# A change to a kernel

A Trainium2 kernel in Tile. Each change is traced through the code before it is run; then its result is given, and at the end why.

## The inputs

From the reference program:

~~~python
D_MODEL = 1024
BATCH = 1
SEQ = 512
DEPTH = 2
GRID_W = 64
CTX_LEN = 256
HEAD_DIM = 64
MIX_WIDTH = 1024
N_MOD = 9
FFN_HIDDEN = 2816
NORM_EPS = 1e-6
FOURIER_GROUPS = 4
FOURIER_WIDTH = FOURIER_GROUPS * HEAD_DIM
GLA_HEADS = 6
GLA_DK = 64
GLA_DV = 128
GLA_GATE_RANK = 16
GLA_TAU = 16.0
GLA_CHUNK = 64
CONV_GROUPS = 4
CONV_WIDTH = CONV_GROUPS * HEAD_DIM
CONV_TAPS = 3
DIFF_HEADS = 6
DIFF_DV = 2 * HEAD_DIM
Q_BLOCK = 128
ROPE_THETA = 10000.0
ROPE_AXIS_DIM = HEAD_DIM // 2
N_EVEN = (DEPTH + 1) // 2
N_ODD = DEPTH // 2
EVEN_SPLITS = (FOURIER_WIDTH, GLA_HEADS * GLA_DK, GLA_HEADS * GLA_DK, GLA_HEADS * GLA_DV, GLA_HEADS * GLA_DV, GLA_GATE_RANK, GLA_GATE_RANK)
EVEN_IN = sum(EVEN_SPLITS)
ODD_SPLITS = (CONV_WIDTH, CONV_WIDTH, CONV_WIDTH, DIFF_HEADS * 2 * HEAD_DIM, DIFF_HEADS * 2 * HEAD_DIM, DIFF_HEADS * DIFF_DV)
ODD_IN = sum(ODD_SPLITS)
kernel_name = 'hybrid_fnet_gla_shortconv_diffattn_prefix_dit'
~~~

The reference program's inputs, by name, type and shape:

~~~text
x: float32 [1, 512, 1024]
c: float32 [1, 1024]
ctx: float32 [1, 256, 1024]
c_ctx: float32 [1024]
ada_w: float32 [2, 1024, 9216]
ada_b: float32 [2, 9216]
norm_ffn1: float32 [2, 1024]
norm_mix: float32 [2, 1024]
norm_ffn2: float32 [2, 1024]
ffn1_w_in: float32 [2, 1024, 5632]
ffn1_w_out: float32 [2, 2816, 1024]
ffn2_w_in: float32 [2, 1024, 5632]
ffn2_w_out: float32 [2, 2816, 1024]
mix_w_out: float32 [2, 1024, 1024]
even_w_in: float32 [1, 1024, 2592]
gla_gate_w: float32 [1, 2, 16, 384]
gla_gate_b: float32 [1, 2, 384]
gla_norm: float32 [1, 128]
odd_w_in: float32 [1, 1024, 3072]
conv_w: float32 [1, 3, 256]
conv_b: float32 [1, 256]
lambda_q1: float32 [1, 64]
lambda_k1: float32 [1, 64]
lambda_q2: float32 [1, 64]
lambda_k2: float32 [1, 64]
diff_norm: float32 [1, 128]
final_norm: float32 [1024]
~~~

## The kernel

This version passes the check below. Parts that the changes do not touch are left out, as marked.

~~~python
import math
from contextlib import ExitStack
import numpy as np
import concourse.bass as bass
import concourse.tile as tile
from concourse import bass_utils, mybir
from concourse._compat import with_exitstack
F32 = mybir.dt.float32
F32R = mybir.dt.float32r
AF = mybir.ActivationFunctionType
ALU = mybir.AluOpType
AX = mybir.AxisListType
P = 128
D = 1024
NK = D // P
LAT = 512
CTX = 256
T = LAT + CTX
NT = T // P
HID = 2816
NF = HID // P
EPS = 1e-6
LAM_INIT = 0.8 - 0.6 * math.exp(-0.3)
TAU = 16.0
HD = 64
CB = 130
LATP = (0, LAT, 0)
CTXP = (LAT, CTX, 1)
PARTS = (LATP, CTXP)
QPARTS = ((0, 256, 0), (256, 256, 0), (512, 256, 1))
NSLOT = 36
NRAW = 3
NWSP = 10
GROUPS = ((0, 6), (6, 12), (12, 18), (18, 22))
PV_NORM = 0
PV_FINAL = 48
PV_GLA = 56
PV_DIFF = 57
PV_CW = 58
PV_CB = 64
PV_ADAB = 66
PV_COND = PV_ADAB + 144
PV_N = PV_COND + 16
CS_ID = 0
CS_MEAN = 128
CS_SEL = 256
CS_N = 288
GC_TF = 0
GC_TB = CB
GC_MF = 2 * CB
GC_MK = GC_MF + 256
GC_DFT = GC_MK + 256
GC_N = GC_DFT + 256
@with_exitstack
def tile_hybrid_backbone(ctx, tc, xT, pvec, lamv, cst, gcst, rope, dft, gwb, condr, ada_w, ada_t,
# ... lines 56 to 58 left out
    const = ctx.enter_context(tc.tile_pool(name="const", bufs=1))
    slots = ctx.enter_context(tc.tile_pool(name="slots", bufs=NSLOT))
    wraw = ctx.enter_context(tc.tile_pool(name="wraw", bufs=NRAW))
    wsp = ctx.enter_context(tc.tile_pool(name="wsp", bufs=NWSP))
    sm = ctx.enter_context(tc.tile_pool(name="sm", bufs=4))
    psum = {}
    def ps2():
        return psum["two"].tile([P, 1024], F32, name="ps2", tag="ps2")
    def ps1():
        return psum["one"].tile([P, 512], F32, name="ps1", tag="ps1")
    def open_psum(stack, n2, n1):
        psum["two"] = stack.enter_context(tc.tile_pool(name="pp", bufs=n2, space=bass.MemoryType.PSUM))
        psum["one"] = stack.enter_context(tc.tile_pool(name="p1", bufs=n1, space=bass.MemoryType.PSUM))
    def slot(n=T, dt=F32):
        t = slots.tile([P, T], dt, name="sl", tag="sl")
        return t[:, :n]
    def rslot(n=T):
        return slot(n, F32R)
    mm = nc.tensor.matmul
    def f(ap):
        return ap.bitcast(F32)
    def mm3(o, wh, wl, xh, xl, start, stop):
        mm(o, wh, xl, start=start, stop=False)
        mm(o, wl, xh, start=False, stop=False)
        mm(o, wh, xh, start=False, stop=stop)
    def split(src, hi, lo, eng=nc.vector):
        nc.scalar.copy(out=hi, in_=src)
        eng.tensor_tensor(out=lo, in0=src, in1=f(hi), op=ALU.subtract)
    def raw_tile():
        return wraw.tile([P, 1024], F32, name="wraw", tag="wraw")
    def wload(src, n=1024, eng=nc.vector):
        raw = raw_tile()
        dst = raw[:, :n]
        if len(src.shape) == 3:
            dst = dst.rearrange("p (a b) -> p a b", a=src.shape[1])
        nc.sync.dma_start(out=dst, in_=src)
        hi = wsp.tile([P, 1024], F32R, name="wh", tag="w")
        lo = wsp.tile([P, 1024], F32R, name="wl", tag="w")
        split(raw[:, :n], hi[:, :n], lo[:, :n], eng)
        return hi, lo
    pv = const.tile([P, PV_N], F32, name="pv")
    nc.scalar.dma_start(out=pv, in_=pvec)
    h = [const.tile([P, T], F32, name=f"h{k}") for k in range(NK)]
    cs = const.tile([P, CS_N], F32, name="cs")
# ... lines 103 to 105 left out
    ident = cs[:, CS_ID:CS_ID + P]
    meanm = cs[:, CS_MEAN:CS_MEAN + P]
    sel = cs[:, CS_SEL:CS_SEL + 32]
    eps = const.tile([P, 1], F32, name="eps")
    nc.vector.memset(eps, EPS)
    condp = const.tile([P, NK, 32], F32, name="condp")
# ... lines 112 to 114 left out
    mods = [const.tile([P, 72, 2], F32, name=f"mods{i}") for i in range(2)]
    amul = [const.tile([P, 3, NK, 2], F32, name=f"amul{i}") for i in range(2)]
    ada_late = []
    bc = {}
    def open_ada(stack, after):
        pool = stack.enter_context(tc.tile_pool(name="cb", bufs=1))
        cb = pool.tile([P, 2, D], F32, name="cb")
        with tc.issue_after(after.ins):
            nc.scalar.dma_start(out=cb, in_=condr.to_broadcast([P, 2, D]))
            nc.scalar.activation(out=cb, in_=cb, func=AF.Silu)
        bc["c"], bc["junk"] = cb, pool.tile([P, D], F32, name="junk")
    def ada_chunk(layer, q):
        t = raw_tile()
        nc.sync.dma_start(out=t, in_=ada_t[layer, q])
        ada_flush()
        ada_late.append(lambda: ada_dot(layer, q, t))
    def ada_dot(layer, q, t):
        m = mods[layer]
        for c in range(2):
            nc.vector.scalar_tensor_tensor(out=bc["junk"], in0=t, scalar=1.0, in1=bc["c"][:, c, :], op0=ALU.mult,
                                           op1=ALU.mult, accum_out=m[:, q, c:c + 1])
        if q % 4 == 3:
            mods_done(layer, q // 4, m[:, q - 3:q + 1, :])
    def ada_flush():
        while ada_late:
            ada_late.pop(0)()
    def ada_piece(box, layer, n, i):
        kh, ch = divmod(i, 2)
        if i == 0:
            box["ps"] = ps1()
        t = raw_tile() if n in (0, 2) and i % 2 else bc["raw"].tile([P, 1024], F32, name="araw", tag="araw")
# ... lines 146 to 154 left out
    def ada_finish(layer, n, tr):
        trv = tr.rearrange("p (B a c) -> p a B c", a=4, c=32)
        pm = ps1()
        for a in range(4):
            mm(pm[32 * a:32 * a + 32, 0:8], sel, trv[:, a, :, 0:2], start=True, stop=True, tile_position=(0, 32 * a))
        mods_done(layer, n, pm[:, 0:8].rearrange("p (b c) -> p b c", c=2))
# ... lines 161 to 175 left out
    def ada_queue(layer, ns):
        for n in ns:
            box = {}
            for i in range(4):
                fillers.append(lambda box=box, n=n, i=i: ada_piece(box, layer, n, i))
    def ada_chunks(layer, qs):
        for q in qs:
            fillers.append(lambda q=q: ada_chunk(layer, q))
    def fill(count=1):
        for _ in range(count):
            if fillers:
                fillers.pop(0)()
            else:
                ada_flush()
    def use_ln_exp(after):
        with tc.issue_after(after.ins):
            nc.scalar.preload_act_table_set("natural_log_exp_and_others")
    def rsqrt(r, v, scale):
        n = r.shape[-1]
        nc.scalar.activation(out=r, in_=v, func=AF.Ln, bias=eps, scale=scale)
        nc.scalar.activation(out=r, in_=r, func=AF.Exp, scale=-0.5)
        e = slot(n)
        nc.vector.scalar_tensor_tensor(out=e, in0=v, scalar=EPS / scale, in1=r, op0=ALU.add, op1=ALU.mult)
        nc.vector.scalar_tensor_tensor(out=e, in0=e, scalar=-0.5 * scale, in1=r, op0=ALU.mult, op1=ALU.mult)
        nc.vector.scalar_tensor_tensor(out=r, in0=e, scalar=1.5, in1=r, op0=ALU.add, op1=ALU.mult)
    class Norm:
        def __init__(self):
            self.seen = set()
            self.done = set()
            self.a = slot()
            self.r = slot()
        def add(self, d, part, eng=nc.gpsimd):
            t0, n, c = part
            acc = self.a[:, t0:t0 + n]
            src = h[d][:, t0:t0 + n]
            if t0 not in self.seen:
                self.seen.add(t0)
                nc.scalar.activation(out=acc, in_=src, func=AF.Square)
            else:
                sq = slot(n)
                last = nc.scalar.activation(out=sq, in_=src, func=AF.Square)
                if d == NK - 1 and t0 == 0:
                    use_ln_exp(last)
                eng.tensor_tensor(out=acc, in0=acc, in1=sq, op=ALU.add)
        def rstd(self, part):
            t0, n, c = part
            if t0 in self.done:
                return self.r[:, t0:t0 + n]
            self.done.add(t0)
            ps = ps1()
            mm(ps[:, :n], meanm, self.a[:, t0:t0 + n], start=True, stop=True)
            r = self.r[:, t0:t0 + n]
            rsqrt(r, ps[:, :n], 1.0)
            return r
    def new_x():
        return [rslot() for _ in range(NK)], [rslot() for _ in range(NK)]
    def prenorm(xs, norm, part, layer, i, ks=range(NK)):
        t0, n, c = part
        r = norm.rstd(part)
        yield
        tts = {}
        def low(q):
            nc.vector.scalar_tensor_tensor(
                out=xs[1][q][:, t0:t0 + n], in0=tts.pop(q), scalar=mods[layer][:, 24 * i + q, c:c + 1],
                in1=f(xs[0][q][:, t0:t0 + n]), op0=ALU.add, op1=ALU.subtract)
# ... lines 241 to 251 left out
    class Next:
        def __init__(self, layer, i, parts):
            self.layer, self.i, self.parts = layer, i, parts
            self.x = None
            self.gens = []
        def __call__(self, norm, part, ks=range(NK)):
            if self.x is None:
                self.x = new_x()
            self.gens.append(prenorm(self.x, norm, part, self.layer, self.i, ks))
        def step(self):
            if self.gens:
                try:
                    next(self.gens[0])
                except StopIteration:
                    self.gens.pop(0)
        def flush(self):
            while self.gens:
                self.step()
    def finish(norm, part):
        t0, n, c = part
        r = norm.rstd(part)
        yield
        for k in range(NK):
            o = slot(n)
            nc.vector.scalar_tensor_tensor(out=o, in0=h[k][:, t0:t0 + n], scalar=pv[:, PV_FINAL + k:PV_FINAL + k + 1],
                                           in1=r, op0=ALU.mult, op1=ALU.mult)
            nc.sync.dma_start(out=out[:, k, t0:t0 + n], in_=o)
            yield
    class Last(Next):
        def __init__(self):
            self.gens = []
        def __call__(self, norm, part):
            self.gens.append(finish(norm, part))
    def proj(o, xs, w, part):
        t0, n, c = part
        for k in range(NK):
            ws = slice(k * P, k * P + P)
            mm3(o, w[0][:, ws], w[1][:, ws], xs[0][k][:, t0:t0 + n], xs[1][k][:, t0:t0 + n], k == 0, k == NK - 1)
    def act(g, u, t0, n, yh, yl):
        v = slot(n)
        silu = nc.scalar.activation(out=v, in_=g, func=AF.Silu)
        nc.vector.tensor_tensor(out=v, in0=v, in1=u, op=ALU.mult)
        split(v, yh[:, t0:t0 + n], yl[:, t0:t0 + n])
        return silu
    def stepping(nxt, d):
        if d == 2:
            nxt.step()
        elif d > 2:
            nxt.step()
            nxt.step()
    def upd(d, ps, part, gcol, layer):
        t0, n, c = part
        hs = h[d][:, t0:t0 + n]
        nc.vector.scalar_tensor_tensor(out=hs, in0=ps[:, :n], scalar=mods[layer][:, gcol + d, c:c + 1],
                                       in1=hs, op0=ALU.mult, op1=ALU.add)
    def ffn(stack, layer, i, nxt, parts, qparts, on_part, first=None):
        xs = nxt.x
# ... lines 309 to 317 left out
            def first(qi):
                t0, n, c = qparts[qi]
                for i in range(2):
                    proj(ps[qi][:, i * 256:i * 256 + n], xs, w0[i], qparts[qi])
                act(ps[qi][:, 0:n], ps[qi][:, 256:256 + n], t0, n, *y0)
# ... lines 323 to 336 left out
        def f_in(fc):
# ... lines 338 to 348 left out
            return y
        def f_out(ys, f0, f1):
            nf = f1 - f0
            for d in range(NK):
                w = wload(w_out[j, d, :, f0 * P:f1 * P], nf * P)
                for part in parts:
                    t0, n, c = part
                    ps = ps1()
                    for q in range(nf):
                        ws = slice(q * P, q * P + P)
                        mm3(ps[:, :n], w[0][:, ws], w[1][:, ws], ys[q][0][:, t0:t0 + n], ys[q][1][:, t0:t0 + n],
                            q == 0, q == nf - 1)
                    upd(d, ps, part, gcol, layer)
                fill()
        def f_out_last(ys, f0, f1):
            nf = f1 - f0
            per = 1024 // (nf * P)
            ws_ = [wload(w_out[j, d0:d0 + per, :, f0 * P:f1 * P].rearrange("d p c -> p d c"))
                   for d0 in range(0, NK, per)]
            norm = Norm()
            for part in qparts:
                t0, n, c = part
                for d in range(NK):
                    w = ws_[d // per]
                    ps = ps1()
                    for q in range(nf):
                        o0 = (d % per) * nf * P + q * P
                        mm3(ps[:, :n], w[0][:, o0:o0 + P], w[1][:, o0:o0 + P], ys[q][0][:, t0:t0 + n],
                            ys[q][1][:, t0:t0 + n], q == 0, q == nf - 1)
                    upd(d, ps, part, gcol, layer)
                    norm.add(d, part)
                    stepping(on_part, d)
                on_part(norm, part)
        pending = None
        for f0, f1 in GROUPS:
            cur = []
            if f0 == 0:
                silu, cur = first or f_first()
                if fillers:
                    open_ada(stack, silu)
            for fc in range(f0 + len(cur), f1):
                cur.append(f_in(fc))
                if fc == f0 and pending:
                    f_out(*pending)
                    pending = None
            pending = (cur, f0, f1)
        while fillers or ada_late:
            fill()
        f_out_last(*pending)
    def mix_out(layer, kcs, ys, parts, on_part=None):
        w = [wload(w_mix[layer, kc]) for kc in kcs]
        norm = Norm() if on_part else None
        for group in ([[p] for p in parts] if on_part else [parts]):
            for d in range(NK):
                for part in group:
                    t0, n, c = part
                    ps = ps1()
                    ws = slice(d * P, d * P + P)
                    for q in range(len(kcs)):
                        mm3(ps[:, :n], w[q][0][:, ws], w[q][1][:, ws], ys[q][0][:, t0:t0 + n],
                            ys[q][1][:, t0:t0 + n], q == 0, q == len(kcs) - 1)
                    upd(d, ps, part, 40, layer)
                    if norm:
                        norm.add(d, part)
                        stepping(on_part, d)
            if norm:
                on_part(norm, group[0])
    def square(o, tot):
        sq = slot(tot)
        nc.scalar.activation(out=sq, in_=o, func=AF.Square)
        return sq
    def head_norm(o, sq, tot, gain):
        r = slot(tot)
        for t0, n in ((0, LAT), (LAT, tot - LAT)):
            if n:
                ps = ps1()
                mm(ps[:, :n], meanm, sq[:, t0:t0 + n], start=True, stop=True)
                rsqrt(r[:, t0:t0 + n], ps[:, :n], float(D // P))
        nc.vector.scalar_tensor_tensor(out=r, in0=o, scalar=gain, in1=r, op0=ALU.mult, op1=ALU.mult)
        return r
    def proj_full(xs, w):
        ps = ps2()
        for part in PARTS:
            proj(ps[:, part[0]:part[0] + part[1]], xs, w, part)
        return ps[:, :T]
    def proj_tokens(xs, src, evac, nxt=None):
        w = [wload(src[:, i * 1024:(i + 1) * 1024]) for i in range(2)]
        for t2 in range(NT // 2):
            ps = ps1()
            for t in (2 * t2, 2 * t2 + 1):
                o = ps[:, (t % 2) * 256:(t % 2) * 256 + 256]
                ts_ = slice(t * P, t * P + P)
                for k in range(NK):
                    ws = slice(k % 4 * 256, k % 4 * 256 + 256)
                    wh, wl = w[k // 4]
                    mm3(o, xs[0][k][:, ts_], xs[1][k][:, ts_], wh[:, ws], wl[:, ws], k == 0, k == NK - 1)
            evac(t2, ps.rearrange("p (t h v) -> p t h v", t=2, h=2))
            if nxt:
                nxt.flush()
    def even_mixer(nxt, on_part):
        xs = nxt.x
        layer = 0
        with ExitStack() as st:
            ev = st.enter_context(tc.tile_pool(name="ev", bufs=1))
            open_psum(st, 2, 4)
            gc = ev.tile([P, GC_N], F32, name="gc")
            nc.scalar.dma_start(out=gc, in_=gcst)
            one = ev.tile([P, 1], F32, name="one")
            nc.gpsimd.memset(one, 0.0)
            nc.gpsimd.memset(one[32:33, :], 1.0)
            gw = slot()
            nc.scalar.dma_start(out=gw, in_=gwb)
# ... lines 461 to 463 left out
            def gates():
                g = proj_full(xs, wload(w_gate))
                nc.scalar.activation(out=zg, in_=g, func=AF.Identity, bias=one)
            def qk(p, i):
                ps = proj_full(xs, wload(w_even[2 + 2 * p + i]))
                t = slot()
                nc.scalar.copy(out=t, in_=ps)
                st_[p]["qk"[i]] = t
            def vals(p):
                v = [slot(), slot()]
                st_[p]["v"] = v
                def evac(t2, ps):
                    for hh in range(2):
                        nc.vector.tensor_copy(
                            out=v[hh][:, t2 * 256:(t2 + 1) * 256].rearrange("p (t v) -> p t v", t=2), in_=ps[:, :, hh, :])
                proj_tokens(xs, w_ev[p], evac, nxt)
            def gate_r(p, i):
                ps = proj_full(xs, wload(w_even[8 + 2 * p + i]))
                t = slot()
                use_ln_exp(nc.scalar.activation(out=t, in_=ps, func=AF.Silu))
                st_[p]["r", i] = t
# ... lines 485 to 502 left out
            def scaled(p, dr):
# ... lines 504 to 512 left out
                eb = sm.tile([P, NT, 2], F32, name="eb", tag="eb")
# ... lines 514 to 520 left out
                for b in range(2):
                    nc.gpsimd.memset(qz[b][0:64, :, 1, :], 0.0)
                    nc.gpsimd.memset(qz[b][64:128, :, 0, :], 0.0)
                    for hh in range(2):
                        rows = slice(64 * hh, 64 * hh + 64)
                        nc.vector.scalar_tensor_tensor(
                            out=qz[b][rows, :, hh, :],
                            in0=s["q"][rows, b * 384:(b + 1) * 384].rearrange("p (c i) -> p c i", i=P),
                            scalar=HD ** -0.5, in1=ep[rows, 3 * b:3 * b + 3, :], op0=ALU.mult, op1=ALU.mult)
                kd = slot()
                nc.vector.tensor_tensor(out=kd, in0=s["k"], in1=em.rearrange("p c i -> p (c i)"), op=ALU.mult)
                last_i = P - 1 if dr == 0 else 0
                el = sm.tile([P, NT, 1], F32, name="el", tag="el")
                nc.vector.tensor_copy(out=el, in_=ep[:, :, last_i:last_i + 1])
                s["qz", dr], s["kd", dr], s["eb", dr], s["el", dr] = qz, kd, eb, el
            def flip_k(p, dr):
                s = st_[p]
                ptr = ps2()
                for c in range(NT):
                    nc.tensor.transpose(ptr[:, c * P:c * P + P], s["kd", dr][:, c * P:c * P + P], ident)
                kT = slot()
                nc.scalar.copy(out=kT, in_=ptr[:, :T])
                s["kT", dr] = kT
            def states(p, dr):
                s = st_[p]
                kT, eb, el = s["kT", dr], s["eb", dr], s["el", dr]
                order = (4, 5, 0, 1, 2, 3) if dr == 0 else (5, 4, 3, 2, 1, 0)
                sp = slot()
                S = sm.tile([P, P], F32, name="gs", tag="gs")
                us = {}
                for n_, c in enumerate(order[:-1]):
                    if n_ % 4 == 0:
                        u = ps1()
                    us[c] = u[:, (n_ % 4) * P:(n_ % 4) * P + P]
                    for hh in range(2):
                        rows = slice(64 * hh, 64 * hh + 64)
                        mm(us[c][rows, :], kT[:, c * P + 64 * hh:c * P + 64 * hh + 64],
                           s["v"][hh][:, c * P:c * P + P], start=True, stop=True, tile_position=(0, 64 * hh))
                for n_, c in enumerate(order):
# ... lines 560 to 571 left out
            def attend(p, chunks):
# ... lines 573 to 576 left out
                for c in chunks:
# ... lines 578 to 582 left out
                    att = sm.tile([P, 256], F32, name="att", tag="att", bufs=2)
# ... lines 584 to 601 left out
            def normed(p):
                s = st_[p]
                s["y"] = []
                sq = [square(s["o"][hh], T) for hh in range(2)]
                for hh in range(2):
                    rn = head_norm(s["o"][hh], sq[hh], T, pv[:, PV_GLA:PV_GLA + 1])
                    nc.vector.tensor_tensor(out=rn, in0=rn, in1=s["r", hh], op=ALU.mult)
                    yh, yl = rslot(), rslot()
                    split(rn, yh, yl)
                    s["y"].append((yh, yl))
            fz = {}
            def fz_in(i):
                ps = proj_full(xs, wload(w_even[i]))
                t = slot()
                nc.scalar.copy(out=t, in_=ps)
                fz["z", i] = t
# ... lines 618 to 630 left out
            def fz_lat(q):
                if q == 0:
                    fz["y"] = [ps1(), ps1()]
                m, t2 = divmod(q, 2)
                tb = ev.tile([P, 1024], F32, name="tb", tag="tb", bufs=2)
                nc.sync.dma_start(out=tb, in_=dft[:, q * 1024:(q + 1) * 1024])
                for i in range(2):
                    for t in (2 * t2, 2 * t2 + 1):
                        mm(fz["y"][i], fz["p", i][m][:, t * P:t * P + P],
                           tb[:, t % 2 * 512:t % 2 * 512 + 512], start=(m == 0 and t == 0), stop=(m == 1 and t == 3))
            def fz_ctx():
                tb = ev.tile([P, 1024], F32, name="tb", tag="tb", bufs=2)
# ... lines 643 to 712 left out
            normed(2)
            mix_out(layer, (0, 1), fz["out"], PARTS)
            mix_out(layer, (4, 5, 6, 7), st_[1]["y"] + st_[2]["y"], QPARTS, on_part)
    def odd_mixer(nxt, on_part):
        xs = nxt.x
        layer = 1
        L = LAT
        with ExitStack() as st:
            od = st.enter_context(tc.tile_pool(name="od", bufs=1))
            open_psum(st, 2, 4)
            cosT, sinT = slot(L), slot(L)
            nc.scalar.dma_start(out=cosT, in_=rope[:, 0:L])
            nc.scalar.dma_start(out=sinT, in_=rope[:, L:2 * L])
            qz = [od.tile([P, 2, L], F32R, name=f"qz{i}") for i in range(2)]
            for z in qz:
                nc.gpsimd.memset(f(z[0:64, 1, :]), 0.0)
                nc.gpsimd.memset(f(z[64:128, 0, :]), 0.0)
            cv = {}
            def conv_in(i):
                pc_ = ps1()
                proj(pc_, xs, wload(w_odd[2 * i]), LATP)
                zc = slot(L)
                nc.scalar.copy(out=zc, in_=pc_)
                cv["zc", i] = zc
            def conv_gate(i):
                px = ps1()
                proj(px, xs, wload(w_odd[2 * i + 1]), LATP)
                u = slot(L + 2)
                nc.vector.memset(u[:, 0:1], 0.0)
                nc.vector.memset(u[:, L + 1:L + 2], 0.0)
                nc.vector.tensor_tensor(out=u[:, 1:L + 1], in0=cv["zc", i], in1=px, op=ALU.mult)
                y = slot(L)
                cw = PV_CW + 3 * i
                nc.vector.tensor_scalar(out=y, in0=u[:, 0:L], scalar1=pv[:, cw:cw + 1],
                                        scalar2=pv[:, PV_CB + i:PV_CB + i + 1], op0=ALU.mult, op1=ALU.add)
                for t in (1, 2):
                    nc.vector.scalar_tensor_tensor(out=y, in0=u[:, t:t + L], scalar=pv[:, cw + t:cw + t + 1], in1=y,
                                                   op0=ALU.mult, op1=ALU.add)
                cv["y", i] = y
            def conv_out(i):
                pb = ps1()
                proj(pb, xs, wload(w_odd[4 + i]), LATP)
                y = cv["y", i]
                nc.vector.tensor_tensor(out=y, in0=y, in1=pb, op=ALU.mult)
                yh, yl = rslot(L), rslot(L)
                split(y, yh, yl)
                cv["out", i] = (yh, yl)
            swap = list(range(16, 32)) + list(range(16))
            def rotate(src):
                x = slot(L)
                nc.scalar.copy(out=x, in_=src)
                sw = slot(L)
                nc.vector.stream_shuffle(out=sw, in_=x, mask=swap)
                nc.vector.tensor_tensor(out=x, in0=x, in1=cosT, op=ALU.mult)
                nc.vector.tensor_tensor(out=sw, in0=sw, in1=sinT, op=ALU.mult)
                nc.vector.tensor_tensor(out=x, in0=x, in1=sw, op=ALU.add)
                return x
            va = {}
            def values(p):
                vh = [rslot(), rslot()]
                vl = [rslot(), rslot()]
                va[p] = (vh, vl)
                def evac(t2, ps):
                    for hh in range(2):
                        sl = slice(t2 * 256, (t2 + 1) * 256)
                        split(ps[:, :, hh, :], vh[hh][:, sl].rearrange("p (t v) -> p t v", t=2),
                              vl[hh][:, sl].rearrange("p (t v) -> p t v", t=2))
                proj_tokens(xs, w_ov[p], evac, nxt)
            hs = {}
            def query(hd):
                pq = ps1()
                proj(pq, xs, wload(w_odd[6 + 2 * hd]), LATP)
                hs["q", hd] = rotate(pq)
            def query_split(hd):
                x = hs["q", hd]
                for s in range(2):
                    rows = slice(64 * s, 64 * s + 64)
                    split(x[rows], qz[0][rows, s, :], qz[1][rows, s, :])
            def keys(hd):
                w = wload(w_odd[7 + 2 * hd])
                pk, pc = ps1(), ps1()
                proj(pk, xs, w, LATP)
                proj(pc[:, 0:CTX], xs, w, CTXP)
                x = rotate(pk)
                kh, kl = rslot(), rslot()
                split(x, kh[:, 0:L], kl[:, 0:L])
                split(pc[:, 0:CTX], kh[:, L:T], kl[:, L:T])
                hs["k", hd] = (kh, kl)
            def attention(hd):
                vh, vl = va[hd // 2][0][hd % 2], va[hd // 2][1][hd % 2]
                kh, kl = hs["k", hd]
                query_split(hd)
                osb = slot(L)
                aa = {}
                def scores(qc):
                    qs = slice(qc * P, qc * P + P)
                    pr, zz = [], []
                    for s in range(2):
                        ps = ps2()
                        for t0, n, c in PARTS:
                            mm3(ps[:, t0:t0 + n], qz[0][:, s, qs], qz[1][:, s, qs], kh[:, t0:t0 + n],
                                kl[:, t0:t0 + n], True, True)
                        m = sm.tile([P, 1], F32, name="mx", tag="mx")
                        nc.vector.tensor_reduce(out=m, in_=ps[:, :T], axis=AX.X, op=ALU.max)
                        nc.vector.tensor_scalar(out=m, in0=m, scalar1=-(HD ** -0.5), scalar2=None, op0=ALU.mult)
                        pe = slot()
                        z = sm.tile([P, 1], F32, name="zs", tag="zs")
                        nc.scalar.activation(out=pe, in_=ps[:, :T], func=AF.Exp, bias=m, scale=HD ** -0.5,
                                             accum_out=z)
                        nc.vector.reciprocal(out=z, in_=z)
                        pr.append(pe)
                        zz.append(z)
                    nc.vector.tensor_tensor(out=zz[1], in0=zz[1], in1=nlam, op=ALU.mult)
                    nc.vector.tensor_scalar(out=pr[0], in0=pr[0], scalar1=zz[0], scalar2=None, op0=ALU.mult)
                    nc.vector.scalar_tensor_tensor(out=pr[0], in0=pr[1], scalar=zz[1], in1=pr[0],
                                                   op0=ALU.mult, op1=ALU.add)
                    aa[qc] = pr[0]
                def weigh(qp):
                    ah, al = [rslot(512) for _ in range(3)], [rslot(512) for _ in range(3)]
                    for b in range(3):
                        ps = ps1()
                        for kc in (2 * b, 2 * b + 1):
                            for i in range(2):
                                o0 = (kc % 2) * 256 + i * P
                                nc.tensor.transpose(ps[:, o0:o0 + P], aa[2 * qp + i][:, kc * P:kc * P + P], ident)
                        split(ps, ah[b], al[b])
                    po = ps1()
                    for kc in range(NT):
                        vs = slice(kc * P, kc * P + P)
                        as_ = slice(kc % 2 * 256, kc % 2 * 256 + 256)
                        mm3(po[:, 0:256], vh[:, vs], vl[:, vs], ah[kc // 2][:, as_], al[kc // 2][:, as_],
                            kc == 0, kc == NT - 1)
                    nc.scalar.copy(out=osb[:, qp * 256:qp * 256 + 256], in_=po[:, 0:256])
                def finish():
                    rn = head_norm(osb, square(osb, L), L, dg)
                    yh, yl = rslot(L), rslot(L)
                    split(rn, yh, yl)
                    hs["y", hd] = (yh, yl)
                return [lambda: scores(0), lambda: scores(1), lambda: scores(2), lambda: weigh(0), lambda: scores(3),
                        lambda: weigh(1), finish]
            def head_out(p):
                mix_out(layer, (2 + 2 * p, 3 + 2 * p), [hs["y", 2 * p], hs["y", 2 * p + 1]], [LATP])
            dense = [
                [lambda: query(1), lambda: keys(1), lambda: values(1)],
                [lambda: query(2), lambda: keys(2), lambda: conv_in(0)],
                [lambda: query(3), lambda: keys(3), lambda: head_out(0), lambda: conv_gate(0)],
                [lambda: query(4), lambda: keys(4), lambda: values(2)],
                [lambda: query(5), lambda: keys(5), lambda: conv_in(1)],
                [lambda: conv_gate(1), lambda: conv_out(0), lambda: conv_out(1),
                 lambda: mix_out(layer, (0, 1), [cv["out", 0], cv["out", 1]], [LATP])],
            ]
            values(0)
            query(0)
            keys(0)
            prev = None
            for hd in range(6):
                work = list(dense[hd])
                cur = attention(hd)
                for tok in "0 D 1 D 2 3 D 4 D 5 6".split():
                    if tok == "D":
                        if work:
                            work.pop(0)()
                    elif tok[0] == "p":
                        if prev:
                            prev[int(tok[1:])]()
                    else:
                        cur[int(tok)]()
                while work:
                    work.pop(0)()
                prev = cur
            for tok in "0 D 1 D 2 3 D 4 D 5 6".split():
                if tok[0] == "p":
                    prev[int(tok[1:])]()
            mix_out(layer, (4, 5, 6, 7), [hs["y", i] for i in range(2, 6)], QPARTS[:2], on_part)
    def dump(stage):
        if stop_at == stage:
            for k in range(NK):
                nc.sync.dma_start(out=dbg[1][:, k, :], in_=h[k])
            return True
        return False
    def run_ffn(layer, i, cur, parts, qparts, nxt, first=None):
        with ExitStack() as st:
            open_psum(st, 2, 4)
            ffn(st, layer, i, cur, parts, qparts, nxt, first)
            if isinstance(nxt, Last):
                nxt.flush()
    nlam = const.tile([P, 1], F32, name="nlam")
    dg = const.tile([P, 1], F32, name="dg")
# ... lines 901 to 919 left out
    def startup(nxt):
        norm = Norm()
        for part in QPARTS:
            for k in range(NK):
                norm.add(k, part, nc.vector)
        with ExitStack() as st:
            psum["one"] = st.enter_context(tc.tile_pool(name="p1", bufs=8, space=bass.MemoryType.PSUM))
            bc["raw"] = st.enter_context(tc.tile_pool(name="araw", bufs=3))
# ... lines 928 to 946 left out
            def products(fc, pi, ks):
                t0, n, g, u = acc[fc][pi]
                for i, o in enumerate((g, u)):
                    wh, wl = w[fc][i]
                    for k in ks:
                        ws = slice(k * P, k * P + P)
                        mm3(o, wh[:, ws], wl[:, ws], nxt.x[0][k][:, t0:t0 + n], nxt.x[1][k][:, t0:t0 + n],
                            k == 0 and (i == 0 or n == LAT), k == NK - 1 and (i == 1 or n == LAT))
# ... lines 955 to 972 left out
    nxt = Next(0, 0, QPARTS)
    first = startup(nxt)
    ada_chunks(0, range(16, 72))
    cur, nxt = nxt, Next(0, 1, QPARTS)
# ... lines 977 to 979 left out
    cur, nxt = nxt, Next(0, 2, QPARTS)
# ... lines 981 to 984 left out
    cur, nxt = nxt, Next(1, 0, QPARTS)
# ... lines 986 to 989 left out
    cur, nxt = nxt, Next(1, 1, QPARTS)
    run_ffn(1, 0, cur, PARTS, QPARTS, nxt)
    cur, nxt = nxt, Next(1, 2, QPARTS[:2])
# ... lines 993 to 996 left out
def _tables():
# ... lines 998 to 1011 left out
    gcst[:, GC_MF:GC_MF + 256] = np.tile(1.0 + np.eye(P), (1, 2))
    gcst[:, GC_MK:GC_MK + 256] = np.tile((t > i).astype(np.float32), (1, 2))
    cst[:, CS_SEL:CS_SEL + 32] = np.tile(np.eye(32), (4, 1))
# ... lines 1015 to 1024 left out
    def dft(nn):
        a = np.arange(nn)
        ang = 2.0 * np.pi * ((a[:, None] * a[None, :]) % nn) / nn
        return np.cos(ang), np.sin(ang)
    tabs = np.zeros((P, 5120), np.float32)
    for nn, o0 in ((LAT, 0), (CTX, 4096)):
# ... lines 1031 to 1037 left out
        sl = slice(64 * b, 64 * b + 64)
# ... lines 1039 to 1041 left out
def _kcols(w, cols):
    return w[:, cols].reshape(NK, P, len(cols)).transpose(1, 0, 2).reshape(P, NK * len(cols))
# ... lines 1044 to 1047 left out
    def cols(v):
        return v.reshape(-1, P).T
    xT = np.concatenate([a["x"][0], a["ctx"][0]], 0).T.reshape(NK, P, T).transpose(1, 0, 2)
    pv = np.zeros((P, PV_N), f32)
# ... lines 1052 to 1068 left out
        for dr in range(2):
# ... lines 1070 to 1089 left out
    for hd in range(6):
# ... lines 1091 to 1099 left out
def kernel(**inputs):
# ... lines 1101 to 1104 left out
    arrays, args = {}, []
    for name, v in _layout(inputs).items():
        v = np.ascontiguousarray(v)
        arrays[f"in_{name}_dram"] = v
        args.append(nc.dram_tensor(f"in_{name}_dram", v.shape, mybir.dt.from_np(v.dtype), kind="ExternalInput").ap())
    args.append(nc.dram_tensor("out_0_dram", (P, NK, LAT), F32, kind="ExternalOutput").ap())
# ... lines 1111 to 1116 left out
~~~

## The check

Each version is built for the chip and then run in the instruction-level simulator with its race detector on. The run must end, and the outputs must be finite and agree with the reference within bounds. A version can fail by a data race, a semaphore race, a deadlock, NaN or inf, wrong values, a read of memory that it has not written, or a refusal by the build. The simulator fills memory that was never written with NaN and refuses most reads of bytes that still belong to an earlier tile. Tile gives a tile its slot at its first write; tiles of one tag take their slots in the order in which the code first writes them, while other ready work may be reordered; a deadlock over slots is found when the kernel is built.

## Change 1, to the kernel above

~~~diff
--- before.py
+++ after.py
@@ -28,6 +28,17 @@
 CTXP = (LAT, CTX, 1)
 PARTS = (LATP, CTXP)
 QPARTS = ((0, 256, 0), (256, 256, 0), (512, 256, 1))
+END = (256, 256, 0)
+END_PARTS = ((0, 256, 0), END)
+ODD_ORDER = """
+v00 flush v01 q0 v02 k0
+S00 q1 S10 k1 S20 T00 ci0 S30 W00 cg0 T10
+S01 q2 S11 W10 k2 S21 T01 F0 co0 S31 W01 v10 T11 v11
+S02 v12 S12 W11 q3 S22 T02 F1 k3 S32 W02 mh0 mh1 T12
+S03 q4 S13 W12 k4 S23 T03 F2 mh2 mh3 S33 W03 v20 T13 v21
+S04 v22 S14 W13 q5 S24 T04 F3 k5 S34 W04 ci1 T14
+S05 cg1 S15 W14 co1 S25 T05 F4 mc0 S35 W05 mc1 mc2 T15 mc3 W15 F5
+"""
 NSLOT = 36
 NRAW = 3
 NWSP = 10
@@ -74,7 +85,14 @@
         return t[:, :n]
     def rslot(n=T):
         return slot(n, F32R)
-    mm = nc.tensor.matmul
+    pinned = []
+    def pin(ins):
+        if pinned:
+            tc.keep_in_program_order(ins)
+    def mm(*args, **kw):
+        pin(nc.tensor.matmul(*args, **kw))
+    def transpose(o, x):
+        pin(nc.tensor.transpose(o, x, ident))
     def f(ap):
         return ap.bitcast(F32)
     def mm3(o, wh, wl, xh, xl, start, stop):
@@ -267,21 +285,29 @@
         def flush(self):
             while self.gens:
                 self.step()
-    def finish(norm, part):
-        t0, n, c = part
-        r = norm.rstd(part)
-        yield
-        for k in range(NK):
-            o = slot(n)
-            nc.vector.scalar_tensor_tensor(out=o, in0=h[k][:, t0:t0 + n], scalar=pv[:, PV_FINAL + k:PV_FINAL + k + 1],
-                                           in1=r, op0=ALU.mult, op1=ALU.mult)
-            nc.sync.dma_start(out=out[:, k, t0:t0 + n], in_=o)
-            yield
     class Last(Next):
         def __init__(self):
             self.gens = []
+            self.scaled = {}
+        def ready(self, d, part):
+            t0, n, c = part
+            per = 512 // n
+            if d % per == 0:
+                self.scaled[t0, d // per] = slot(512).rearrange("p (d t) -> p d t", t=n)
+            nc.scalar.activation(out=self.scaled[t0, d // per][:, d % per, :], in_=h[d][:, t0:t0 + n],
+                                 func=AF.Identity, scale=pv[:, PV_FINAL + d:PV_FINAL + d + 1])
         def __call__(self, norm, part):
-            self.gens.append(finish(norm, part))
+            self.gens.append(self.finish(norm, part))
+        def finish(self, norm, part):
+            t0, n, c = part
+            per = 512 // n
+            r = norm.rstd(part)
+            yield
+            for i in range(NK // per):
+                o = self.scaled[t0, i]
+                nc.vector.tensor_tensor(out=o, in0=o, in1=r.unsqueeze(1).to_broadcast([P, per, n]), op=ALU.mult)
+                nc.sync.dma_start(out=out[:, i * per:(i + 1) * per, t0:t0 + n], in_=o)
+                yield
     def proj(o, xs, w, part):
         t0, n, c = part
         for k in range(NK):
@@ -366,7 +392,7 @@
             ws_ = [wload(w_out[j, d0:d0 + per, :, f0 * P:f1 * P].rearrange("d p c -> p d c"))
                    for d0 in range(0, NK, per)]
             norm = Norm()
-            for part in qparts:
+            for part in (END_PARTS if isinstance(on_part, Last) else qparts):
                 t0, n, c = part
                 for d in range(NK):
                     w = ws_[d // per]
@@ -376,8 +402,10 @@
                         mm3(ps[:, :n], w[0][:, o0:o0 + P], w[1][:, o0:o0 + P], ys[q][0][:, t0:t0 + n],
                             ys[q][1][:, t0:t0 + n], q == 0, q == nf - 1)
                     upd(d, ps, part, gcol, layer)
-                    norm.add(d, part)
-                    stepping(on_part, d)
+                    norm.add(d, part, nc.vector if part is END else nc.gpsimd)
+                    if isinstance(on_part, Last):
+                        on_part.ready(d, part)
+                    stepping(on_part, d + 1 if isinstance(on_part, Last) else d)
                 on_part(norm, part)
         pending = None
         for f0, f1 in GROUPS:
@@ -431,20 +459,47 @@
         for part in PARTS:
             proj(ps[:, part[0]:part[0] + part[1]], xs, w, part)
         return ps[:, :T]
+    def token_part(xs, w, t2, evac):
+        ps = ps1()
+        for t in (2 * t2, 2 * t2 + 1):
+            o = ps[:, (t % 2) * 256:(t % 2) * 256 + 256]
+            ts_ = slice(t * P, t * P + P)
+            for k in range(NK):
+                ws = slice(k % 4 * 256, k % 4 * 256 + 256)
+                wh, wl = w[k // 4]
+                mm3(o, xs[0][k][:, ts_], xs[1][k][:, ts_], wh[:, ws], wl[:, ws], k == 0, k == NK - 1)
+        evac(t2, ps.rearrange("p (t h v) -> p t h v", t=2, h=2))
+    def halves(src):
+        return [src[:, i * 1024:(i + 1) * 1024] for i in range(2)]
     def proj_tokens(xs, src, evac, nxt=None):
-        w = [wload(src[:, i * 1024:(i + 1) * 1024]) for i in range(2)]
+        w = [wload(x) for x in halves(src)]
         for t2 in range(NT // 2):
-            ps = ps1()
-            for t in (2 * t2, 2 * t2 + 1):
-                o = ps[:, (t % 2) * 256:(t % 2) * 256 + 256]
-                ts_ = slice(t * P, t * P + P)
-                for k in range(NK):
-                    ws = slice(k % 4 * 256, k % 4 * 256 + 256)
-                    wh, wl = w[k // 4]
-                    mm3(o, xs[0][k][:, ts_], xs[1][k][:, ts_], wh[:, ws], wl[:, ws], k == 0, k == NK - 1)
-            evac(t2, ps.rearrange("p (t h v) -> p t h v", t=2, h=2))
+            token_part(xs, w, t2, evac)
             if nxt:
                 nxt.flush()
+    class Weights:
+        def __init__(self, *srcs):
+            self.srcs = srcs
+            self.tiles = []
+    def run_steps(steps):
+        uses = [st[0] if isinstance(st, tuple) else None for st in steps]
+        todo = []
+        for w in uses:
+            if w is not None and w not in todo:
+                todo.append(w)
+        live = 0
+        for i, st in enumerate(steps):
+            w = uses[i]
+            while todo and (w in todo or (i and live + len(todo[0].srcs) <= NWSP // 2)):
+                nw = todo.pop(0)
+                nw.tiles = [wload(x) for x in nw.srcs]
+                live += len(nw.srcs)
+            if w is None:
+                st()
+            else:
+                st[1](w.tiles)
+                if w not in uses[i + 1:]:
+                    live -= len(w.srcs)
     def even_mixer(nxt, on_part):
         xs = nxt.x
         layer = 0
@@ -537,7 +592,7 @@
                 s = st_[p]
                 ptr = ps2()
                 for c in range(NT):
-                    nc.tensor.transpose(ptr[:, c * P:c * P + P], s["kd", dr][:, c * P:c * P + P], ident)
+                    transpose(ptr[:, c * P:c * P + P], s["kd", dr][:, c * P:c * P + P])
                 kT = slot()
                 nc.scalar.copy(out=kT, in_=ptr[:, :T])
                 s["kT", dr] = kT
@@ -720,7 +775,7 @@
         with ExitStack() as st:
             od = st.enter_context(tc.tile_pool(name="od", bufs=1))
             open_psum(st, 2, 4)
-            cosT, sinT = slot(L), slot(L)
+            cosT, sinT = od.tile([P, L], F32, name="cosT"), od.tile([P, L], F32, name="sinT")
             nc.scalar.dma_start(out=cosT, in_=rope[:, 0:L])
             nc.scalar.dma_start(out=sinT, in_=rope[:, L:2 * L])
             qz = [od.tile([P, 2, L], F32R, name=f"qz{i}") for i in range(2)]
@@ -728,15 +783,15 @@
                 nc.gpsimd.memset(f(z[0:64, 1, :]), 0.0)
                 nc.gpsimd.memset(f(z[64:128, 0, :]), 0.0)
             cv = {}
-            def conv_in(i):
+            def conv_in(i, w):
                 pc_ = ps1()
-                proj(pc_, xs, wload(w_odd[2 * i]), LATP)
+                proj(pc_, xs, w[0], LATP)
                 zc = slot(L)
                 nc.scalar.copy(out=zc, in_=pc_)
                 cv["zc", i] = zc
-            def conv_gate(i):
+            def conv_gate(i, w):
                 px = ps1()
-                proj(px, xs, wload(w_odd[2 * i + 1]), LATP)
+                proj(px, xs, w[0], LATP)
                 u = slot(L + 2)
                 nc.vector.memset(u[:, 0:1], 0.0)
                 nc.vector.memset(u[:, L + 1:L + 2], 0.0)
@@ -749,9 +804,9 @@
                     nc.vector.scalar_tensor_tensor(out=y, in0=u[:, t:t + L], scalar=pv[:, cw + t:cw + t + 1], in1=y,
                                                    op0=ALU.mult, op1=ALU.add)
                 cv["y", i] = y
-            def conv_out(i):
+            def conv_out(i, w):
                 pb = ps1()
-                proj(pb, xs, wload(w_odd[4 + i]), LATP)
+                proj(pb, xs, w[0], LATP)
                 y = cv["y", i]
                 nc.vector.tensor_tensor(out=y, in0=y, in1=pb, op=ALU.mult)
                 yh, yl = rslot(L), rslot(L)
@@ -768,43 +823,41 @@
                 nc.vector.tensor_tensor(out=x, in0=x, in1=sw, op=ALU.add)
                 return x
             va = {}
-            def values(p):
-                vh = [rslot(), rslot()]
-                vl = [rslot(), rslot()]
-                va[p] = (vh, vl)
+            def values(p, t2, w):
+                if t2 == 0:
+                    va[p] = [rslot(), rslot()], [rslot(), rslot()]
+                vh, vl = va[p]
                 def evac(t2, ps):
                     for hh in range(2):
                         sl = slice(t2 * 256, (t2 + 1) * 256)
                         split(ps[:, :, hh, :], vh[hh][:, sl].rearrange("p (t v) -> p t v", t=2),
                               vl[hh][:, sl].rearrange("p (t v) -> p t v", t=2))
-                proj_tokens(xs, w_ov[p], evac, nxt)
+                token_part(xs, w, t2, evac)
             hs = {}
-            def query(hd):
+            def query(hd, w):
                 pq = ps1()
-                proj(pq, xs, wload(w_odd[6 + 2 * hd]), LATP)
+                proj(pq, xs, w[0], LATP)
                 hs["q", hd] = rotate(pq)
             def query_split(hd):
                 x = hs["q", hd]
                 for s in range(2):
                     rows = slice(64 * s, 64 * s + 64)
                     split(x[rows], qz[0][rows, s, :], qz[1][rows, s, :])
-            def keys(hd):
-                w = wload(w_odd[7 + 2 * hd])
+            def keys(hd, w):
                 pk, pc = ps1(), ps1()
-                proj(pk, xs, w, LATP)
-                proj(pc[:, 0:CTX], xs, w, CTXP)
+                proj(pk, xs, w[0], LATP)
+                proj(pc[:, 0:CTX], xs, w[0], CTXP)
                 x = rotate(pk)
                 kh, kl = rslot(), rslot()
                 split(x, kh[:, 0:L], kl[:, 0:L])
                 split(pc[:, 0:CTX], kh[:, L:T], kl[:, L:T])
                 hs["k", hd] = (kh, kl)
             def attention(hd):
-                vh, vl = va[hd // 2][0][hd % 2], va[hd // 2][1][hd % 2]
-                kh, kl = hs["k", hd]
-                query_split(hd)
-                osb = slot(L)
-                aa = {}
+                aa, at = {}, {}
                 def scores(qc):
+                    if qc == 0:
+                        query_split(hd)
+                    kh, kl = hs["k", hd]
                     qs = slice(qc * P, qc * P + P)
                     pr, zz = [], []
                     for s in range(2):
@@ -827,62 +880,84 @@
                     nc.vector.scalar_tensor_tensor(out=pr[0], in0=pr[1], scalar=zz[1], in1=pr[0],
                                                    op0=ALU.mult, op1=ALU.add)
                     aa[qc] = pr[0]
-                def weigh(qp):
-                    ah, al = [rslot(512) for _ in range(3)], [rslot(512) for _ in range(3)]
+                def turn(qp):
+                    ah, al = at[qp] = [rslot() for _ in range(2)], [rslot() for _ in range(2)]
                     for b in range(3):
                         ps = ps1()
                         for kc in (2 * b, 2 * b + 1):
                             for i in range(2):
                                 o0 = (kc % 2) * 256 + i * P
-                                nc.tensor.transpose(ps[:, o0:o0 + P], aa[2 * qp + i][:, kc * P:kc * P + P], ident)
-                        split(ps, ah[b], al[b])
+                                transpose(ps[:, o0:o0 + P], aa[2 * qp + i][:, kc * P:kc * P + P])
+                        if b == 1:
+                            split(ps[:, 0:256], ah[0][:, 512:768], al[0][:, 512:768])
+                            split(ps[:, 256:512], ah[1][:, 0:256], al[1][:, 0:256])
+                        else:
+                            o0 = b // 2 * 256
+                            split(ps, ah[b // 2][:, o0:o0 + 512], al[b // 2][:, o0:o0 + 512])
+                def weigh(qp):
+                    if qp == 0:
+                        aa["o"] = slot(L)
+                    osb = aa["o"]
+                    ah, al = at[qp]
+                    vh, vl = va[hd // 2][0][hd % 2], va[hd // 2][1][hd % 2]
                     po = ps1()
                     for kc in range(NT):
                         vs = slice(kc * P, kc * P + P)
-                        as_ = slice(kc % 2 * 256, kc % 2 * 256 + 256)
-                        mm3(po[:, 0:256], vh[:, vs], vl[:, vs], ah[kc // 2][:, as_], al[kc // 2][:, as_],
+                        as_ = slice(kc % 3 * 256, kc % 3 * 256 + 256)
+                        mm3(po[:, 0:256], vh[:, vs], vl[:, vs], ah[kc // 3][:, as_], al[kc // 3][:, as_],
                             kc == 0, kc == NT - 1)
                     nc.scalar.copy(out=osb[:, qp * 256:qp * 256 + 256], in_=po[:, 0:256])
+                    if qp == 1:
+                        aa["sq"] = square(osb, L)
                 def finish():
-                    rn = head_norm(osb, square(osb, L), L, dg)
+                    rn = head_norm(aa["o"], aa["sq"], L, dg)
                     yh, yl = rslot(L), rslot(L)
                     split(rn, yh, yl)
                     hs["y", hd] = (yh, yl)
-                return [lambda: scores(0), lambda: scores(1), lambda: scores(2), lambda: weigh(0), lambda: scores(3),
-                        lambda: weigh(1), finish]
-            def head_out(p):
-                mix_out(layer, (2 + 2 * p, 3 + 2 * p), [hs["y", 2 * p], hs["y", 2 * p + 1]], [LATP])
-            dense = [
-                [lambda: query(1), lambda: keys(1), lambda: values(1)],
-                [lambda: query(2), lambda: keys(2), lambda: conv_in(0)],
-                [lambda: query(3), lambda: keys(3), lambda: head_out(0), lambda: conv_gate(0)],
-                [lambda: query(4), lambda: keys(4), lambda: values(2)],
-                [lambda: query(5), lambda: keys(5), lambda: conv_in(1)],
-                [lambda: conv_gate(1), lambda: conv_out(0), lambda: conv_out(1),
-                 lambda: mix_out(layer, (0, 1), [cv["out", 0], cv["out", 1]], [LATP])],
-            ]
-            values(0)
-            query(0)
-            keys(0)
-            prev = None
+                steps = {f"S{q}": (lambda q=q: scores(q)) for q in range(4)}
+                for q in range(2):
+                    steps[f"T{q}"] = lambda q=q: turn(q)
+                    steps[f"W{q}"] = lambda q=q: weigh(q)
+                steps["F"] = finish
+                return steps
+            def mix_part(kcs, ys, ds, w):
+                for d in ds:
+                    ps = ps1()
+                    ws = slice(d * P, d * P + P)
+                    for q in range(len(kcs)):
+                        yh, yl = ys()[q]
+                        mm3(ps, w[q][0][:, ws], w[q][1][:, ws], yh, yl, q == 0, q == len(kcs) - 1)
+                    upd(d, ps, LATP, 40, layer)
+            wv = [Weights(*halves(w_ov[p])) for p in range(3)]
+            wh = Weights(w_mix[layer, 2], w_mix[layer, 3])
+            wc = Weights(w_mix[layer, 0], w_mix[layer, 1])
+            D = {}
             for hd in range(6):
-                work = list(dense[hd])
-                cur = attention(hd)
-                for tok in "0 D 1 D 2 3 D 4 D 5 6".split():
-                    if tok == "D":
-                        if work:
-                            work.pop(0)()
-                    elif tok[0] == "p":
-                        if prev:
-                            prev[int(tok[1:])]()
-                    else:
-                        cur[int(tok)]()
-                while work:
-                    work.pop(0)()
-                prev = cur
-            for tok in "0 D 1 D 2 3 D 4 D 5 6".split():
-                if tok[0] == "p":
-                    prev[int(tok[1:])]()
+                D[f"q{hd}"] = Weights(w_odd[6 + 2 * hd]), lambda w, hd=hd: query(hd, w)
+                D[f"k{hd}"] = Weights(w_odd[7 + 2 * hd]), lambda w, hd=hd: keys(hd, w)
+            for p in range(3):
+                for t2 in range(3):
+                    D[f"v{p}{t2}"] = wv[p], lambda w, p=p, t2=t2: values(p, t2, w)
+            for i in range(2):
+                D[f"ci{i}"] = Weights(w_odd[2 * i]), lambda w, i=i: conv_in(i, w)
+                D[f"cg{i}"] = Weights(w_odd[2 * i + 1]), lambda w, i=i: conv_gate(i, w)
+                D[f"co{i}"] = Weights(w_odd[4 + i]), lambda w, i=i: conv_out(i, w)
+            for i in range(4):
+                ds = (2 * i, 2 * i + 1)
+                D[f"mh{i}"] = wh, lambda w, ds=ds: mix_part((2, 3), lambda: (hs["y", 0], hs["y", 1]), ds, w)
+                D[f"mc{i}"] = wc, lambda w, ds=ds: mix_part((0, 1), lambda: (cv["out", 0], cv["out", 1]), ds, w)
+            att = [attention(hd) for hd in range(6)]
+            steps = []
+            for tok in ODD_ORDER.split():
+                if tok == "flush":
+                    steps.append(nxt.flush)
+                elif tok in D:
+                    steps.append(D[tok])
+                else:
+                    steps.append(att[int(tok[-1])][tok[:-1]])
+            pinned.append(1)
+            run_steps(steps)
+            pinned.clear()
             mix_out(layer, (4, 5, 6, 7), [hs["y", i] for i in range(2, 6)], QPARTS[:2], on_part)
     def dump(stage):
         if stop_at == stage:
~~~

### Trace

1. Hunks in order.
- Constants: `END`, `END_PARTS` and the token string `ODD_ORDER`.
- `mm` and `transpose` become wrappers that may call `tc.keep_in_program_order`; they return nothing.
- `Last` gains `ready` (ACT writes to "sl" slots) and a `finish` method (vector multiply, DMA to `out`).
- `f_out_last` uses `END_PARTS`, another add engine for the end, and another step rate.
- `token_part`, `halves`, `Weights`, `run_steps`: tag "w", 10 slots, two per matrix.
- `flip_k`: wrapper only. `cosT`, `sinT` move from "sl" to `od`.
- Odd mixer: weights passed in, `values` in thirds, `weigh` split into `turn` and `weigh`, four full slots for the turned attention, order taken from `ODD_ORDER`. Tags "sl" (36), ps1 (4), ps2 (2).

2. Are all tokens defined, and is each name written before its reader? `att[int(tok[-1])][tok[:-1]]` maps S13 to head 3, chunk 1. Each S0h follows qh and kh. T0 follows S0 and S1; T1 follows S3. W02 follows v12 and W04 follows v22. mh0 follows F0 and F1; mc0 follows co0 and co1. Each line of the order satisfies these. The local `D = {}` shadows 1024 only inside `odd_mixer`, and `head_norm` is outside it. Closed.

3. Does the space hold? `od` was two qz of 4096 B, now plus two of 2048 B: 12288 B. The even mixer's `ev` at the same place holds `gc` 4112 + two tb of 4096 + `one`, already 12308 B. So `od` stays under a pool that fits.

4. Can weights exceed 10 "w" tiles? First trip: `i` is 0, v0 is forced, live is 2. At `flush`, q0, k0 and q1 make live 5. Prefetch requires `live + len(todo[0].srcs) <= NWSP // 2`. Forced loads are the risk. v12 precedes q3, so v1+q3+k3 is 4 and mh waits. mh+q4+k4 is 4; v2 comes after mh or with live at most 5. v22 precedes q5. The final mc (2) follows co1. No forced load goes past 5. Closed.

5. Does the flush placement leave x unwritten? v00 reads tokens 0 to 255, the first QPART, as earlier; `nxt.flush` runs before v01, and everything is normalised before q0. `prenorm` is partly left out, but its call order is kept.

6. Is the re-cut attention indexed alike on both sides? b=0 writes kc 0,1 into `ah[0]` 0..511. b=1 writes kc 2 to `ah[0][:, 512:768]` and kc 3 to `ah[1][:, 0:256]`. b=2 writes `ah[1]` 256..767. `weigh` reads `ah[kc // 3]` at `kc % 3 * 256`: kc 2 at 512, kc 3 at 0, kc 5 at 512. They agree, and every read byte is written.

7. Do 36 "sl" slots suffice with TensorE pinned? xs holds 16 until co1. After k0: 16 + v0 4 + q 1 + k 2 = 23. At T00 the peak is 32. W10 is the last reader of head 0's `vh`/`vl`, so v0 falls to 2.
At S31: xs 16, v0 2, k1 2, q2 1, k2 2, aa 1, at 4, y0 2, conv out 2 = 32, plus two exponentials 34.
At T11 after v10: 32 + 4 = 36, then aa leaves, 34. S02: q2 leaves, 33, plus 2 is 35. S12: 34 plus 2 is exactly 36. W11 drops to 30.

8. Line three, k3: xs 16, v1 4, k2 2, out0 2, y0 and y1 4, q3 1, aa 1, at 4 = 34. `x` and `kh` make 36, and `kl` would be number 37. Does this deadlock? The next pinned TensorE work is S32, which reads k2 for the last time and writes only two ps2 tiles, released by S22. It needs no slot, so k2's two slots come free and `kl` proceeds. S32's exponentials then reach 36.

9. Line four, S13: xs 16, v1 4, k3 2, out0 2, y 4, osb 1, at 4, aa 1, q4 1 = 35. The second `pe` is number 37. S13's matmuls have both ps2 tiles because S03's exponentials are done; W12's matmuls follow, need one ps1 tile and no slot, and release `at` (4) and head 2's values (2). It goes on.

10. T03: 34 live, four new. `ah[0]` and `al[0]` fill 36; the b=2 transposes need only a third ps1 tile out of four, and then release two aa. Then 36 live. F2: its mean matmul frees `sq`, so `r` gets the 36th; `e` waits. mh2 and mh3 come next on TensorE, use other ps1 tiles and `upd` only, and release y0 and y1. `e` proceeds. No cycle.

11. Lines five and six: k5 repeats k3 with S34 freeing k4. After ci1, T14 has 33 + 4 with two aa released by its transposes: 35. S05 reaches 36. cg1's `u` is 36, `zc` leaves, `y` is 36, `u` leaves: 35. S15's second `pe` is again 37 and W14 frees six. co1 then frees xs's 16. The closing `new_x` has 8 y slots beside it. Closed.

12. Does qz get overwritten early? `query_split` at S0 of the next head is written after S3 of the last in code; Tile orders write after read. PSUM is 2×2 + 4 banks, unchanged.

13. The tail. `END_PARTS` covers 0..511. `per` is 512 // 256 = 2; d=0 allocates and d=1 fills the second half. `ready` follows `upd` for that d, so it reads the final h. `finish` multiplies `o` [P,2,256] by broadcast `r` and stores `out[:, 2i:2i+2, t0:t0+n]`: eight stores cover the output. pv·h·r equals the old product. The second part's generator is drained by `nxt.flush()` while PSUM is open. Slots: 8 ys + 2 norm + 8 scaled + temporaries, far under 36. The ACT scale is a [P,1] pointer, which the Trainium skill's ScalarE page allows.
Is `add` on vector legal? It is an SBUF add; only the engine differs.

14. `mm` returns None; no printed caller uses a return. `keep_in_program_order` and `unsqueeze` are builder calls whose behaviour is not printed; no failure follows from that. The left-out bodies named in the change keep their calls.

15. Weighing: no wrong index, unwritten byte or space fault was found. The riskiest place is the slot budget at k3, S13 and F2, where a 37th tile waits; each is closed by the next pinned matmuls (S32, W12, mh3), which need no slot and release some. The forecast is a pass, with a slot deadlock as the residual risk.

Verdict before the run: it passes the check (chance of passing: 80 in 100).

### Result

The version passed the check.

## Why change 1 passed

A near version deadlocked:

~~~text
DeadlockException: Deadlock detected!
Tile sl_18017 (needed by I-18019, InstActivation from kernel.py::873) is waiting for a slot of tag 'sl' (without tag= or offset=, a tile's tag is its name) of pool 'slots' (bufs=36); all of that tag's slots are held by sl_16766, sl_16767, sl_16768, sl_16769, sl_16770, sl_16771, sl_16772, sl_16773, sl_16774, sl_16775, sl_16776, sl_16777, sl_16778, sl_16779, sl_16780, sl_16781, sl_17142, sl_17143, sl_17164, sl_17165, sl_17166, sl_17167, sl_17665, sl_17666, sl_17735, sl_17736, sl_17737, sl_17738, sl_17823, sl_17897, sl_17898, sl_17899, sl_17900, sl_17901, sl_17902, sl_18003.
[cut]
~~~

From that version to this one (the hunks that bear on the fault; 2 others are left out):

~~~diff
--- before.py
+++ after.py
@@ -33,9 +33,9 @@
 ODD_ORDER = """
 v00 flush v01 q0 v02 k0
-S00 q1 S10 k1 S20 T00 v10 S30 W00 v11 T10 v12
-S01 q2 S11 W10 k2 S21 T01 F0 ci0 S31 W01 cg0 T11
-S02 q3 S12 W11 k3 S22 T02 F1 co0 S32 W02 v20 T12
-S03 q4 S13 W12 k4 S23 T03 F2 mh0 mh1 S33 W03 mh2 mh3 T13 v21
-S04 q5 S14 W13 v22 S24 T04 F3 k5 S34 W04 ci1 T14
+S00 q1 S10 k1 S20 T00 ci0 S30 W00 cg0 T10
+S01 q2 S11 W10 k2 S21 T01 F0 co0 S31 W01 v10 T11 v11
+S02 v12 S12 W11 q3 S22 T02 F1 k3 S32 W02 mh0 mh1 T12
+S03 q4 S13 W12 k4 S23 T03 F2 mh2 mh3 S33 W03 v20 T13 v21
+S04 v22 S14 W13 q5 S24 T04 F3 k5 S34 W04 ci1 T14
 S05 cg1 S15 W14 co1 S25 T05 F4 mc0 S35 W05 mc1 mc2 T15 mc3 W15 F5
 """
@@ -776,5 +776,5 @@
             od = st.enter_context(tc.tile_pool(name="od", bufs=1))
             open_psum(st, 2, 4)
-            cosT, sinT = slot(L), slot(L)
+            cosT, sinT = od.tile([P, L], F32, name="cosT"), od.tile([P, L], F32, name="sinT")
             nc.scalar.dma_start(out=cosT, in_=rope[:, 0:L])
             nc.scalar.dma_start(out=sinT, in_=rope[:, L:2 * L])
@@ -882,5 +882,5 @@
                     aa[qc] = pr[0]
                 def turn(qp):
-                    ah, al = at[qp] = [rslot(512) for _ in range(3)], [rslot(512) for _ in range(3)]
+                    ah, al = at[qp] = [rslot() for _ in range(2)], [rslot() for _ in range(2)]
                     for b in range(3):
                         ps = ps1()
~~~

The riskiest resource is tag `sl`, 36 slots, because `tc.keep_in_program_order` stops TensorE from skipping ahead to the matmuls that free slots.

The near version shows the break. Its list splits, by the code's allocation order, into 16 x tiles, `cosT` and `sinT` (2), first values (4), head 1's keys (2), second values (4), one `osb`, six turned tiles of T10, and sl_18003: 36. That attribution is likely; the message names only tiles. sl_18003 and sl_18017 are then the two `pe` of S01. The second waits; its `ps2` stays held, so pinned S11 cannot get its second `ps2`, and W10 behind it, which would free the six, never runs.

At the same S01 the passing version holds 16 + 4 + 2 + 1 + 4 + 1 (conv `y`) = 28, and 30 with both `pe`. Three edits do it: `cosT`, `sinT` in `od` (2), `[rslot() for _ in range(2)]` (2), and v10 moved behind W01 (4).

Later a 37th tile is asked for at k3, S13, T03, F2, k5, T14 and S15, but slot-free pinned TensorE work (matmuls, or at T03 and T14 the turn's own last transposes) follows each time and releases some. The deciding rule, a waiting tile against program-ordered releases, comes from the code and the message.

On a chip. No chip run of this version is shown, and a pass in the simulator leaves that open.

The trace in hindsight. The forecast was right. Steps 7 to 11 decided it: they run the slot count through `ODD_ORDER` and close each wait for a 37th tile with the next TensorE work. Recounted, 32 at T00, 36 at T11 and S12, 34 before k3, 35 before S13, 34 before T03 and 35 before S15 all hold; so do 12288 B and 12308 B, and the weight counts. Step 5 leaned on the partly left-out `prenorm`, and step 14 on unprinted behaviour of `keep_in_program_order`; the pass settles both for the checker. It also settles the residual doubt about a slot deadlock. No second fault was named.

To carry over. When a change pins TensorE to program order, count the live tiles of the shared tag at each token, and at every wait check that the pinned instructions up to the next release need neither that tag nor a PSUM tile held by the waiter.
